# A change to a kernel

A Trainium2 kernel in raw Bass. Each change is traced through the code before it is run; then its result is given, and at the end why.

## The inputs

From the reference program:

~~~python
D_MODEL = 1024
BATCH = 1
SEQ = 256
DEPTH = 1
LRU_WIDTH = 512
LRU_BLOCKS = 8
LRU_BD = LRU_WIDTH // LRU_BLOCKS
LRU_C = 8.0
CONV_W = 4
DIFF_HEADS = 4
DIFF_HD = 64
DIFF_QBLK = 128
SWA_HEADS = 8
SWA_KV_HEADS = 2
SWA_GROUP = SWA_HEADS // SWA_KV_HEADS
SWA_HD = 64
WINDOW = 128
SWA_BLK = WINDOW
N_BRANCHES = 3
BRANCH_WIDTH = 512
REL_BUCKETS = 32
REL_MAX_DIST = 128
N_ATTN_HEADS = DIFF_HEADS + SWA_HEADS
N_EXPERTS = 32
TOP_K = 4
D_FF = 1024
SWIGLU_LIMIT = 7.0
SWIGLU_ALPHA = 1.702
MOE_BLK = 128
NORM_EPS = 1e-6
NEG_INF = -1e30
IN_SPLITS = (LRU_WIDTH, LRU_WIDTH,
             DIFF_HEADS * 2 * DIFF_HD, DIFF_HEADS * 2 * DIFF_HD, DIFF_HEADS * 2 * DIFF_HD,
             SWA_HEADS * SWA_HD, SWA_KV_HEADS * SWA_HD, SWA_KV_HEADS * SWA_HD,
             N_BRANCHES * D_MODEL)
IN_WIDTH = sum(IN_SPLITS)
MEM_LEN = 256
SSM_WIDTH = 512
SSM_GROUP = 16
SSM_GROUPS = SSM_WIDTH // SSM_GROUP
SSM_STATE = 64
DSA_HEADS = 8
DSA_HEAD_DIM = 64
IDX_HEADS = 4
IDX_DIM = 64
def setup_inputs(seed=0):
    out = dict(first_inputs(seed))
    for name, value in second_inputs(seed + 1).items():
        if name != "x":
            out[name + "_2"] = value
    return out
def setup_inputs(seed=0):
    import zlib
    import numpy as np
    out = dict(_drawn_inputs(seed))
    spreads = {}
    factors = {'norm_mix': 3.009,
     'lru_ba': 8.0,
     'lru_bx': 8.0,
     'diff_qnorm': 3.5,
     'diff_knorm': 8.0,
     'diff_subln': 3.221,
     'swa_qnorm': 6.079,
     'swa_knorm': 4.982,
     'swa_sinks': 5.72,
     'b1': 4.225,
     'b2': 5.015,
     'g_mem_2': 8.0,
     'lam_re_2': 200.0,
     'c_re_2': 175.616,
     'g_q_2': 30.292,
     'g_k_2': 28.281,
     'g_qm_2': 8.0,
     'g_km_2': 8.0,
     'b_expert_2': 34.092,
     'lam_im_2': 64.0,
     'log_dt_2': 64.0,
     'b_re_2': 64.0,
     'b_im_2': 64.0,
     'c_im_2': 64.0,
     'w_glu_2': 4.536,
     'g_ffn_2': 6.79,
     'b_group_2': 8.0}
    for name, (base, spread) in spreads.items():
        noise = np.random.default_rng([zlib.crc32(name.encode()), seed]).standard_normal(out[name].shape)
        drawn = base * np.exp(spread * noise) if base else spread * noise
        out[name] = jnp.asarray(drawn.astype(out[name].dtype))
    for name, factor in factors.items():
        out[name] = (out[name] * factor).astype(out[name].dtype)
    return out
~~~

## The kernel

This version passes the check below. Parts that the changes do not touch are left out, as marked.

~~~python
import math
from contextlib import ExitStack
import numpy as np
import concourse.bass as bass
from concourse import mybir
ALU = mybir.AluOpType
ACT = mybir.ActivationFunctionType
F32 = mybir.dt.float32
I32 = mybir.dt.int32
AX = mybir.AxisListType.X
NSLOT = 7
SLOT = 4096
# ... lines 13 to 21 left out
ALL = (0, 1, 2, 3, 4, 5, 6, 7)
# ... lines 23 to 42 left out
class Queue:
    def __init__(self, e, sem):
        self.e, self.sem, self.n, self.met = e, sem, 0, {}
    def wait_ge(self, sem, value):
        if self.met.get(id(sem), 0) < value:
            self.e.wait_ge(sem, value)
            self.met[id(sem)] = value
    @property
    def own(self):
        self.wait_ge(self.sem, self.n)
        return self.e
    def __call__(self, ins):
        ins.then_inc(self.sem, 1)
        self.n += 1
        return self.n
    def mark(self):
        return (self.sem, self.n)
def bc(ap, axis, shape):
    return ap.unsqueeze(axis).to_broadcast(shape)
def kpn(w):
    return w.rearrange("(k p) n -> p k n", p=128)
# ... lines 64 to 72 left out
def build(nc, a, out, ctx):
# ... lines 74 to 80 stand in the diff
                 for i in range(2)]
    s_pb, s_bb = sem("s_pb"), sem("s_bb")
    ring = ctx.enter_context(nc.sbuf_tensor("ring", [128, NSLOT * SLOT], F32))
    ar = ctx.enter_context(nc.sbuf_tensor("ar", [128, 24400], F32))
    small = ctx.enter_context(nc.sbuf_tensor("small", [128, 128], F32))
    psum = ctx.enter_context(nc.psum_tensor("ps", [128, 4096], F32))
    banks = [psum[:, 512 * i:512 * i + 512] for i in range(8)]
    gd = nc.dram_tensor("bias_rows", (12, 384), F32).ap()
    pe, act, dve, pool, got, wts, slot, bank = (Marks(0) for _ in range(8))
    read = Marks((s_pe, 0))
    tables = (pe, act, dve, pool, got, wts, slot, bank, read)
    def A(off, *shape, part=None):
        n = int(np.prod(shape))
        return cut(ar[:, off:off + n] if part is None else ar[part[0]:part[1], off:off + n], shape)
    def RG_(i, off, *shape):
        n = int(np.prod(shape))
        return cut(ring[:, i * SLOT + off:i * SLOT + off + n], shape)
    def ps(*name):
        return banks[bank[name if len(name) > 1 else name[0]]]
# ... lines 100 to 102 left out
    X, XN, HT, Y, GMo, GFo, KMTo, VMo, CST, VCo, COL = (
        10832, 12880, 14928, 16976, 19024, 20048, 21072, 22096, 23120, 23760, 23888)
    XV, XNV, YV = A(X, 2, 1024), A(XN, 2, 1024), A(Y, 2, 1024)
    HV = A(HT, 8, 256)
    GM, GF = A(GMo, 1024), A(GFo, 1024)
    KMT, VM = A(KMTo, 4, 256), A(VMo, 2, 512)
    ident, j8, ones, iota, upper = (A(CST + 128 * i, 128) for i in range(5))
    VC = A(VCo, 128)
    CMB, RK, CO_, CNI = A(COL, 2, 32), A(COL + 64, 2, 32), A(COL + 128, 2, 32), A(COL + 192, 32)
    CB = A(COL, 8, 32)
    V2, WI = A(COL, 2, 64), A(COL + 128, 2, 4)
    col_at = [COL + 256]
    def cols(*shape):
        o = col_at[0]
        col_at[0] += int(np.prod(shape))
        assert col_at[0] <= COL + 512
        return A(o, *shape)
    b_router, sinks, nsink, mod = cols(32), cols(8), cols(8), cols(2, 16)
    A1, A2, cc, sp, spt, halfb = cols(8), cols(8), cols(8), cols(4), cols(4), cols(8)
# ... lines 122 to 139 stand in the diff
            ("sqn", a["swa_qnorm"][0:1, :], 1), ("skn", a["swa_knorm"][0:1, :], 1)]
    for name, _, n in vecs:
        rows[name] = row_at[0]
        row_at[0] += n
    NROW = row_at[0]
    vcol = lambda name, i=0, n=1: VC[:, rows[name] + i:rows[name] + i + n]
    VR = A(0, 128)
# ... lines 147 to 153 stand in the diff
    WA, WX = A(WAXo, 4, 128), A(WAXo + 512, 4, 128)
    B2 = A(8960, 1024, part=(0, 32))
# ... lines 156 to 159 left out
    KM, KMJ = RG_(5, 2048, 2, 512), RG_(5, 3072, 2, 512)
    R, GRT = RG_(6, 0, 12, 256), RG_(6, 3072, 4, 256)
    QT, KT = A(XN, 4, 256), A(XN + 1024, 4, 256)
# ... lines 163 to 165 left out
    MEMT = A(Y, 8, 256)
# ... lines 167 to 204 left out
    MSK, RL, VAL, SCO = A(GMo + 960, 2, 256), A(8192, 4, 256), A(GMo + 1472, 256), A(GMo + 1728, 256)
# ... lines 206 to 210 left out
    E40, R40, EX = A(10160, 2, 40), A(10384, 2, 40), A(10320, 2, 32)
# ... lines 212 to 217 stand in the diff
        held, turn, count = [None] * NSLOT, {}, [0] * NSLOT
        def fetch(name, src, *shape, lane):
            k = turn.get(lane, 0)
            turn[lane] = k + 1
            i = lane[k % len(lane)]
            if held[i] is not None:
                q.wait_ge(done, pe[("free",) + held[i]])
            q.e.dma_start(RG_(i, 0, *shape), src).then_inc(sems[i], 16)
            count[i] += 16
            held[i] = tag + name
            slot[tag + name], wts[tag + name] = i, count[i]
        return fetch
# ... lines 230 to 262 stand in the diff
            fetch((name,), w_in2[:, :, c0:c0 + n], 8, n, lane=d2)
# ... lines 264 to 279 left out
        for tb in range(2):
            q.wait_ge(s_dve, dve["out", tb])
            q.e.dma_start(out[0, 128 * tb:128 * tb + 128, :], XV[:, tb, :]).then_inc(s_out, 16)
        q.wait_ge(s_out, 32)
    class Tensor:
        def __init__(self, t, sems, tag=()):
            self.t, self.sems, self.tag, self.held, self.turn = t, sems, tag, {}, {}
        def claim(self, *name, lane=ALL):
            name = name if len(name) > 1 else name[0]
            k = self.turn.get(lane, 0)
            self.turn[lane] = k + 1
            i = lane[k % len(lane)]
            if i in self.held:
                self.t.wait_ge(*read[self.held[i]])
            self.held[i] = name
            bank[name] = i
            return banks[i]
        def weights(self, *name):
            name = self.tag + name
            self.t.wait_ge(self.sems[slot[name]], wts[name])
            return slot[name]
        def free(self, *name):
            pe[("free",) + self.tag + name] = self.t.n
        def sums(self, o, pairs):
            for i, (l, r) in enumerate(pairs):
                ins = self.t.e.matmul(o, l, r, start=(i == 0), stop=(i == len(pairs) - 1))
            return self.t(ins)
# ... lines 307 to 311 left out
    def tensor(t):
# ... lines 313 to 316 left out
        tensor_past1(t)
# ... lines 318 to 390 stand in the diff
            pe[name, k] = t(ins)
    def proj_f(t, w, name):
        W = RG_(w.weights(name), 0, 8, 512)
# ... lines 394 to 397 left out
    def proj_r(t, w, name, n):
        W = RG_(w.weights(name), 0, 8, n)
        for tb in range(2):
# ... lines 401 to 403 left out
    def gate_half(t, w, blk, i):
        c, tb, half = i // 4, i // 2 % 2, i % 2
        if half == 0:
            w.claim("gate", blk, c, tb, lane=FILL)
        W = RG_(w.weights("gate", blk, c), 0, 8, 512)
        b = ps("gate", blk, c, tb)
# ... lines 410 to 426 left out
        pe["pt", blk, u] = t(ins)
# ... lines 428 to 436 stand in the diff
        t.wait_ge(s_wa, got["wa"])
# ... lines 438 to 443 left out
        proj_r(t, w, "sq", 512)
# ... lines 445 to 450 stand in the diff
        turned(t, w, "sqT", SQ, 4)
# ... lines 452 to 456 left out
        t.wait_ge(s_g, 32)
        def scores(u):
# ... lines 459 to 461 left out
            for i in range(2):
                r = slice(64 * i, 64 * i + 64)
                if u < 8:
                    q, k, bias = QT[r, n, TB(tb)], KT[r, n, 0:nk], R[:, n, 256 - nk:256]
                else:
                    q, k, bias = SQT[r, n, TB(tb)], KT2[r, n // 2, 0:nk], R[:, 4 + 2 * n + i, 256 - nk:256]
# ... lines 468 to 485 left out
        for s in range(18):
# ... lines 487 to 490 left out
                turn_p(t, w, 1, u, (0,) if u < 8 else (0, 1), u // 4 % 2 + 1)
# ... lines 492 to 497 stand in the diff
        for n in order:
            t.wait_ge(s_dve, dve["branch", blk, n])
            for h in range(2):
                W = RG_(w.weights(name, n, h), 0, 4, 512)
# ... lines 502 to 504 left out
                w.free(name, n, h)
# ... lines 506 to 514 stand in the diff
            for h in range(2):
                b = w.claim("wo", blk, tb, h)
# ... lines 517 to 522 stand in the diff
        n, met = q.n, dict(q.met)
# ... lines 524 to 527 left out
        with q.e.Else():
            q.e.wait_ge(q.sem, n)
            q.e.nop().then_inc(q.sem, q.n - n)
    def tensor_route(t, w, m, W, n, cap):
        b = w.claim("rt", m)
        t.wait_ge((s_rt, s_r2)[m - 1], got["rt", m])
        for tb in range(2):
            pe["rt", m, tb] = w.sums(b[:, 64 * tb:64 * tb + n], [(HV[:, k, TB(tb)], W[:, k, :]) for k in range(8)])
        for k in range(0, 8, 2):
            b = w.claim("rows", m, k)
            for i in range(2):
# ... lines 539 to 546 stand in the diff
    def gather(t, w, m, u, lane):
# ... lines 548 to 553 left out
        t.wait_ge(s_act, act["rows", m])
# ... lines 555 to 559 left out
    def spread(t, w, m, u, lane):
# ... lines 561 to 567 left out
        if m == 1:
# ... lines 569 to 574 stand in the diff
        tensor_route(t, w, 1, WR1, 32, 128)
        b = w.claim("ct")
        t.wait_ge(s_dve, dve["cmb", 1])
# ... lines 578 to 589 stand in the diff
        gather(t, w, 1, 0, TL1)
        for u in range(NE):
# ... lines 592 to 594 left out
            def layer1(b, n, arrive):
                W = []
# ... lines 597 to 607 left out
            def layer2(b, n, arrive):
                for s in range(4):
                    if arrive and s % 2 == 0:
                        w.weights("w2", u, s // 2)
                    W = RG_(slot["w2", u, s // 2], 0, 2, 2, 1024)
# ... lines 613 to 656 left out
    def tensor_dense2(t, w):
# ... lines 658 to 662 left out
        t.wait_ge(s_ssm, got["lam"])
# ... lines 664 to 669 left out
        for i in range(2):
# ... lines 671 to 676 left out
            t.wait_ge(s_bc, got["bc"])
# ... lines 678 to 760 left out
        W = RG_(w.weights("glu"), 0, 4, 512)
# ... lines 762 to 978 left out
        for tb in range(2):
            dve["out", tb] = v(v.own.tensor_tensor(XV[:, tb, :], XV[:, tb, :], YV[:, tb, :], ALU.add))
    def mean_root(v, ss, width, name):
        dve["ms", name] = v(v.own.tensor_scalar(ss, ss, 1.0 / width, 1e-6, ALU.mult, ALU.add))
        v.wait_ge(s_act, act["root", name])
    def scaled_rows(v, dst, src, r):
        for tb in range(2):
            n = v(v.own.tensor_scalar(dst[:, tb, :], src[:, tb, :], r[:, tb:tb + 1], None, ALU.mult))
        return n
    def features(v, name, dst, A_, B_):
        for k in range(8):
            v.wait_ge(s_pe, pe[name, k])
            b = ps(name, k)[:, 0:256]
            if B_ is None:
                n = v(v.own.tensor_scalar(dst[:, k, :], b, A_[:, k:k + 1], None, ALU.mult))
            else:
                n = v(v.own.tensor_scalar(dst[:, k, :], b, A_[:, k:k + 1], B_[:, k:k + 1], ALU.mult, ALU.add))
            read[name, k] = v.mark()
        dve[name] = n
    def turned_v(v, name, dst, n, gain, after=None):
        for c in range(n):
            v.wait_ge(s_pe, pe[name, c] if after is None else after)
# ... lines 1001 to 1007 stand in the diff
        read["gs"] = v.mark()
# ... lines 1009 to 1073 stand in the diff
        v(v.own.tensor_scalar(sp, vcol("lam", 0, 4), -1.0, 0.0, ALU.mult, ALU.max))
# ... lines 1075 to 1089 left out
    def vector_weights(v, blk, u, nk, sink):
# ... lines 1091 to 1096 left out
            n = v(v.own.tensor_scalar(p[:, i, 0:nk], p[:, i, 0:nk], st[:, 6 + i:7 + i], None, ALU.mult))
# ... lines 1098 to 1103 stand in the diff
            v(v.own.tensor_scalar(x, XR[:, c, :], vcol("conv_w", 12 + c), vcol("conv_b", c), ALU.mult, ALU.add))
# ... lines 1105 to 1111 left out
        v(v.own.scalar_tensor_tensor(out=XR, in0=XR, scalar=1.0, in1=bc(sp, 2, [128, 4, 256]),
                                     op0=ALU.add, op1=ALU.mult))
        dve["rg"] = v.n
        v(v.own.scalar_tensor_tensor(out=XC, in0=IG, scalar=1.0, in1=XC, op0=ALU.add, op1=ALU.mult))
        v.wait_ge(s_act, act["aa"])
        v(v.own.tensor_tensor(IG, AA, AA, ALU.mult))
        dve["mult"] = v(v.own.scalar_tensor_tensor(out=XR, in0=IG, scalar=1.0, in1=XR, op0=ALU.add, op1=ALU.mult))
# ... lines 1119 to 1129 left out
        mean_root(v, nrm[:, 0:52], 64.0, "qk")
# ... lines 1131 to 1136 stand in the diff
        dve["sk2"] = v(v.own.tensor_copy(SK2.rearrange("p b (k d w) -> p (b k) d w", k=2, d=2),
# ... lines 1138 to 1149 left out
                dve["branch", 1, 0] = v(v.own.tensor_tensor(XR, XR, GRT, ALU.mult))
        for s in range(18):
# ... lines 1152 to 1168 left out
            if s >= 2:
# ... lines 1170 to 1175 left out
                else:
# ... lines 1177 to 1182 stand in the diff
        v(v.own.tensor_reduce(nrm[:, 0:8], j3, AX, ALU.add))
        mean_root(v, nrm[:, 0:8], 128.0, "od")
        v(v.own.reciprocal(nrm[:, 0:8], nrm[:, 0:8]))
# ... lines 1186 to 1192 stand in the diff
                o = XV[:, tb, HALF(h)]
# ... lines 1194 to 1196 left out
    def vector_merge(v, blk, name, order, between):
        first = order[0]
        for n in order:
            for h in range(2):
                v.wait_ge(s_act, act["gate", blk, 5])
# ... lines 1202 to 1212 left out
        dve["mg", blk] = v.n
# ... lines 1214 to 1219 stand in the diff
        v(v.own.tensor_scalar(CO_, rk, float(cap), None, ALU.is_ge))
        v(v.own.tensor_tensor(CO_, CO_, CMB, ALU.mult))
        v(v.own.scalar_tensor_tensor(out=RK, in0=rk, scalar=1.0, in1=SEL, op0=ALU.add, op1=ALU.mult))
# ... lines 1223 to 1262 left out
    def vector_moe1(v):
        v.wait_ge(s_act, act["sq", "x1"])
# ... lines 1265 to 1270 stand in the diff
        v.wait_ge(s_b, got["b"])
        b = ps("rt", 1)[:, 0:128].rearrange("p (b n) -> p b n", b=2)[:, :, 0:32]
        v(v.own.tensor_tensor(E[:, :, 0:32], b, bc(b_router, 1, [128, 2, 32]), ALU.add))
        read["rt", 1] = v.mark()
        for tb in range(2):
            v(v.own.max(TOP[:, tb, :], E[:, tb, :]))
        dve["nm", 1] = v(v.own.tensor_scalar(NM, TOP[:, :, 0], -1.0, None, ALU.mult))
        v(v.own.memset(TOP[:, :, 4:8], LOW))
        for tb in range(2):
# ... lines 1280 to 1283 left out
        v(v.own.tensor_reduce(SM, CMB, AX, ALU.add))
# ... lines 1285 to 1299 stand in the diff
        dve["banks"] = dve_n
        for u in range(NE):
            for n in range(4):
                M = TM[n % 2]
# ... lines 1304 to 1328 left out
    def vector_dense2(v):
        for tb in range(2):
            v(v.own.tensor_tensor(YV[:, tb, :], YV[:, tb, :], GF, ALU.mult))
            dve["x2", tb] = v(v.own.tensor_tensor(XV[:, tb, :], XV[:, tb, :], YV[:, tb, :], ALU.add))
        v.wait_ge(s_act, act["sq", "x2"])
# ... lines 1334 to 1351 left out
        v.wait_ge(s_pos, got["pos"])
        v(v.own.tensor_copy(PR, PRI.bitcast(I32)))
        own = KD
        v(v.own.tensor_tensor(own, PR.rearrange("p (b q) -> p b q", b=2), bc(ident, 1, [128, 2, 128]), ALU.mult))
        v(v.own.tensor_reduce(POS, own, AX, ALU.add))
        for tb in range(2):
# ... lines 1358 to 1431 left out
        def index(tb):
            M = MSK[:, tb, :]
# ... lines 1434 to 1506 left out
        dve["branch", 2, 0] = v(v.own.tensor_tensor(OSS, YG, SGT, ALU.mult))
        vector_merge(v, 2, "up", (2, 1, 0), None)
        for tb in range(2):
# ... lines 1510 to 1514 left out
    def vector_moe2(v):
        v.wait_ge(s_act, act["sq", "x3"])
# ... lines 1517 to 1522 left out
        v.wait_ge(s_pe, pe["rt", 2, 1])
        v.wait_ge(s_r2, got["rt", 2])
        b = ps("rt", 2)[:, 0:128].rearrange("p (b n) -> p b n", b=2)[:, :, 0:36]
# ... lines 1526 to 1528 left out
        for tb in range(2):
            v(v.own.max(T8[:, tb, :], E16[:, tb, :]))
        dve["nm", 2] = v(v.own.tensor_scalar(NM, T8[:, :, 0], -1.0, None, ALU.mult))
        v(v.own.memset(T8[:, :, 1:8], LOW))
        for tb in range(2):
# ... lines 1534 to 1540 left out
        for tb in range(2):
            v(v.own.max(T8[:, tb, :], E40[:, tb, :]))
        v.wait_ge(s_act, act["gg"])
        dve["nm", 3] = v(v.own.tensor_scalar(NM, T8[:, :, 0], -1.0, None, ALU.mult))
        v(v.own.reciprocal(GG, GS2))
        v(v.own.memset(T8[:, :, 2:8], LOW))
        for tb in range(2):
# ... lines 1548 to 1583 left out
    def root(s, ss, name):
        s.wait_ge(s_dve, dve["ms", name])
        act["root", name] = s(s.own.activation(ss, ss, ACT.Sqrt))
    def squares(s, name, src, junk, ss):
        for tb in range(2):
            n = s(s.own.activation(junk[:, tb, :], src[:, tb, :], ACT.Square, accum_out=ss[:, tb:tb + 1]))
# ... lines 1590 to 1598 stand in the diff
               (sinks, a["swa_sinks"][0:1, :].partition_broadcast(128))]
# ... lines 1600 to 1612 stand in the diff
            for hf in range(2):
                r = slice(64 * hf, 64 * hf + 64)
# ... lines 1615 to 1641 stand in the diff
                n = s(s.own.activation(dst[:, tb, :], ps("kv", h, tb)[:, :], ACT.Copy))
# ... lines 1643 to 1649 stand in the diff
# ... lines 1650 to 1652 left out
    def scalar_gate(s, blk, g):
        c, tb = g // 2, g % 2
        s.wait_ge(s_pe, pe["gate", blk, c, tb])
        n = s(s.own.activation(GATE[c][:, tb, :], ps("gate", blk, c, tb)[:, :], ACT.Tanh, scale=0.5))
# ... lines 1657 to 1677 left out
    def scalar_mt(s, blk):
        for k in range(8):
            s.wait_ge(s_pe, pe[f"mt{blk}", k])
# ... lines 1681 to 1683 left out
    def scalar_dense1(s):
# ... lines 1685 to 1704 left out
        for tb in range(2):
# ... lines 1706 to 1714 left out
        s.wait_ge(s_g, 32)
# ... lines 1716 to 1730 left out
        for tb in range(2):
# ... lines 1732 to 1736 left out
        for dst, src in ((PRI.bitcast(I32), a["positions_2"][0:1, :].partition_broadcast(128)),
                         (GQ, a["g_q_2"][0:1, :].partition_broadcast(128)),
                         (GK, a["g_k_2"][0:1, :].partition_broadcast(128)), (INV, a["consts"][:, 1408:1440])):
            s.e.dma_start(dst, src).then_inc(s_pos, 16)
# ... lines 1741 to 1744 left out
            b = ps("rows", m, k)
# ... lines 1746 to 1770 left out
    def scalar_moe1(s):
# ... lines 1772 to 1774 left out
        for tb in range(2):
# ... lines 1776 to 1779 left out
        for u in range(NE):
            for n in range(4):
                M = TM[n % 2]
# ... lines 1783 to 1811 left out
        for tb in range(2):
# ... lines 1813 to 1824 left out
        for C, nm in ((CR, "c_re_2"), (CI, "c_im_2")):
# ... lines 1826 to 1851 left out
        for tb in range(2):
# ... lines 1853 to 1907 left out
        for tb in range(2):
# ... lines 1909 to 1915 left out
        for tb in range(2):
# ... lines 1917 to 1920 left out
        for tb in range(2):
# ... lines 1922 to 2037 left out
~~~

## The check

Each version is built for the chip and then run in the instruction-level simulator with its race detector on. The run must end, and the outputs must be finite and agree with the reference within bounds. A version can fail by a data race, a semaphore race, a deadlock, NaN or inf, wrong values, a read of memory that it has not written, or a refusal by the build. The simulator fills memory that was never written with NaN and refuses most reads of bytes that still belong to an earlier tile.

## Change 1, to the kernel above

~~~diff
--- before.py
+++ after.py
@@ -74,7 +74,8 @@
     sem = lambda name: ctx.enter_context(nc.semaphore(name))
     s_pe, s_act, s_dve, s_pool = (sem(n) for n in ("s_pe", "s_act", "s_dve", "s_pool"))
     s_w = [sem(f"s_w{i}") for i in range(NSLOT)]
-    s_x, s_c, s_vr, s_b, s_gb, s_g, s_wa = (sem(n) for n in ("s_x", "s_c", "s_vr", "s_b", "s_gb", "s_g", "s_wa"))
+    s_x, s_c, s_c2, s_cv, s_vr, s_b, s_gb, s_g, s_wa = (
+        sem(n) for n in ("s_x", "s_c", "s_c2", "s_cv", "s_vr", "s_b", "s_gb", "s_g", "s_wa"))
     s_rt, s_b1, s_b2, s_pos, s_ssm, s_bc, s_r2, s_out = (
         sem(n) for n in ("s_rt", "s_b1", "s_b2", "s_pos", "s_ssm", "s_bc", "s_r2", "s_out"))
     past_sems = [[sem(f"p{n}{i}") for n in ("pe", "act", "dve")] + [[sem(f"pw{i}_{j}") for j in range(NSLOT)]]
@@ -122,18 +123,20 @@
     lam, g8, ssx, rx = cols(4), cols(1), cols(2), cols(2)
     ssm_, rm = cols(2), cols(2)
     POS = cols(2)
+    cg = cols(16)
+    craw, gmem = cg[:, 0:8], cg[:, 8:16]
     st_ = [small[:, 16 * i:16 * i + 16] for i in range(2)]
     nrm = small[:, 32:92]
     FLG = [small[:, 100 + 2 * i:102 + 2 * i] for i in range(2)]
     rows, row_at = {}, [0]
     r8 = lambda v: v.rearrange("(c p) -> c p", p=128)
-    vecs = [("c", r8(a["c"][0]), 8), ("b_ada0", r8(a["b_ada"][0, 0:2048]), 16),
+    vecs = [("b_ada0", r8(a["b_ada"][0, 0:2048]), 16),
             ("b_ada3", r8(a["b_ada"][0, 3072:5120]), 16), ("norm_mix", r8(a["norm_mix"][0]), 8),
             ("norm_ffn", r8(a["norm_ffn"][0]), 8),
             ("conv_w", a["conv_w"][0].rearrange("t (c p) -> (t c) p", p=128), 16),
             ("conv_b", r8(a["conv_b"][0]), 4), ("ba", r8(a["lru_ba"][0]), 4), ("bx", r8(a["lru_bx"][0]), 4),
             ("lam", r8(a["lru_lambda"][0]), 4), ("g_mix", r8(a["g_mix_2"][0]), 8),
-            ("g_mem", r8(a["g_mem_2"][0]), 8), ("g_ffn", r8(a["g_ffn_2"][0]), 8),
+            ("g_ffn", r8(a["g_ffn_2"][0]), 8),
             ("d_skip", r8(a["d_skip_2"][0]), 4), ("subln", r8(a["diff_subln"][0]), 1),
             ("g_qm", r8(a["g_qm_2"][0]), 1), ("g_km", r8(a["g_km_2"][0]), 1),
             ("dqn", a["diff_qnorm"][0:1, :], 1), ("dkn", a["diff_knorm"][0:1, :], 1),
@@ -147,7 +150,8 @@
     OH, MK, GS, REL = A(128, 384, part=(0, 32)), A(512, 384, part=(0, 12)), A(896, 384, part=(0, 12)), A(
         1280, 12, part=(0, 32))
     LAMV, LJ = A(1296, 4, 64), A(1552, 2, 64)
-    MR = [A(1680 + 128 * i, 128) for i in range(2)]
+    CGR = A(8704, 128, part=(0, 16))
+    MR = [A(8448 + 128 * i, 128) for i in range(2)]
     GATE = [A(1024 * c, 2, 512) for c in range(6)]
     ODT, OST = A(6144, 4, 256), A(7168, 4, 256)
     WR1, SK, SV, WAXo = A(8192, 8, 32), A(9216, 2, 128), A(9472, 2, 128), 9728
@@ -212,6 +216,7 @@
     w_in, w_in2 = kpn(a["w_in"][0]), kpn(a["w_in_2"][0])
     w_ada = kpn(a["w_ada"][0])
     wkv = kpn(a["w_mem_kv_2"][0])
+    LATE = {1: (2, 1), 5: (3, 0), 9: (3, 1)}
     HALF = lambda h: slice(512 * h, 512 * h + 512)
     TB = lambda tb: slice(128 * tb, 128 * tb + 128)
     def fetcher(q, sems, done, tag=()):
@@ -230,33 +235,47 @@
     def sync(q):
         fetch = fetcher(q, s_w, s_pe)
         d1 = (0, 1, 2, 3)
-        for p in range(6):
-            if p == 2:
-                fetch(("mem",), a["mem_2"][0].rearrange("(b p) d -> p b d", p=128), 2, 1024, lane=d1)
-                for h in range(2):
-                    fetch(("kv", h), wkv[:, :, HALF(h)], 8, 512, lane=d1)
+        def ada(p, h):
+            fetch(("ada", p, h), w_ada[:, :, 1024 * p + 512 * h:1024 * p + 512 * h + 512], 8, 512, lane=d1)
+        def gate(c):
+            fetch(("gate", 1, c), w_in[:, :, 3328 + 512 * c:3840 + 512 * c], 8, 512, lane=d1)
+        def branch(n):
             for h in range(2):
-                fetch(("ada", p, h), w_ada[:, :, 1024 * p + 512 * h:1024 * p + 512 * h + 512], 8, 512, lane=d1)
+                fetch(("br", n, h), kpn(a["w_branch"][0, n])[:, :, HALF(h)], 4, 512, lane=d1)
+        fetch(("mem",), a["mem_2"][0].rearrange("(b p) d -> p b d", p=128), 2, 1024, lane=d1)
+        for h in range(2):
+            fetch(("kv", h), wkv[:, :, HALF(h)], 8, 512, lane=d1)
+        for p in range(2):
+            for h in range(2):
+                ada(p, h)
         for name, c0, n in (("xr", 0, 512), ("gr", 512, 512), ("dq", 1024, 512), ("dk", 1536, 512),
                             ("dv", 2048, 512), ("sq", 2560, 512), ("skv", 3072, 256)):
             fetch((name,), w_in[:, :, c0:c0 + n], 8, n, lane=d1)
-        for c in range(6):
-            fetch(("gate", 1, c), w_in[:, :, 3328 + 512 * c:3840 + 512 * c], 8, 512, lane=d1)
-        for n in (0, 2, 1):
-            for h in range(2):
-                fetch(("br", n, h), kpn(a["w_branch"][0, n])[:, :, HALF(h)], 4, 512, lane=d1)
+        for c, part in ((0, (2, 0)), (1, (2, 1)), (2, (3, 0)), (3, (3, 1))):
+            gate(c)
+            ada(*part)
+        gate(4)
+        gate(5)
+        branch(0)
+        branch(2)
+        ada(4, 0)
+        branch(1)
+        ada(4, 1)
         for h in range(2):
             fetch(("wo", 1, h), kpn(a["w_out"][0])[:, :, HALF(h)], 8, 512, lane=d1)
+        ada(5, 0)
+        ada(5, 1)
+        m1 = (4, 5, 6, 0, 1, 2, 3)
         q.wait_ge(s_pe, pe["br", 1, 1, 1])
         q.wait_ge(s_dve, dve["od"])
         for u in range(NE):
             w1, w2 = a["w1"][0, u], a["w2"][0, u]
             for c in range(4):
                 fetch(("w1", u, c), w1[256 * c:256 * c + 256, :].rearrange("(p r) n -> p r n", r=2), 2, 2048,
-                      lane=ALL[:7])
+                      lane=m1)
             for g in range(2):
                 fetch(("w2", u, g), w2[512 * g:512 * g + 512, :].rearrange("(s p r) n -> p s r n", s=2, r=2),
-                      2, 2, 1024, lane=ALL[:7])
+                      2, 2, 1024, lane=m1)
         sync_past1(q)
         d2 = (0, 1, 2)
         for name, c0, n in (("u", 0, 512), ("q2", 512, 512), ("kqi", 1024, 452), ("qm", 1476, 512)):
@@ -318,73 +337,60 @@
         tensor_dense2(t, w)
         tensor_moe2(t, w)
         tensor_past2(t)
+    def tensor_ada(t, w, p, h, lane=ALL):
+        W = RG_(w.weights("ada", p, h), 0, 8, 512)
+        b = w.claim("ada", p, h, lane=lane)
+        t.wait_ge(s_dve, dve["cb"])
+        for k in range(8):
+            for j in range(4):
+                ins = t.e.matmul(b[32 * j:32 * j + 32, 0:128], CB[:, k, :], W[:, k, TB(j)], start=(k == 0),
+                                 stop=(k == 7))
+        pe["ada", p, h] = t(ins)
+        w.free("ada", p, h)
+    def tensor_ada_out(t, w, p, h, lane=ALL):
+        b = w.claim("mod", p, h, lane=lane)
+        t.wait_ge(s_dve, dve["mr", p, h])
+        if p in (2, 5):
+            for j in range(4):
+                ins = t.e.matmul(b[:, TB(j)], ident[:, 32 * j:32 * j + 1].to_broadcast([128, 128]), MR[h],
+                                 start=True, stop=True)
+            pe["mod", p, h] = t(ins)
+        else:
+            pe["mod", p, h] = t(t.e.transpose(b[:, 0:128], MR[h], ident))
     def tensor_start(t, w):
         e = t.e
-        t.wait_ge(s_c, 32)
+        t.wait_ge(s_c, 16)
+        t.wait_ge(s_cv, 32)
+        b = w.claim("cg")
+        pe["cg"] = t(e.transpose(b[:, 0:16], CGR, ident[0:16, 0:16]))
+        MX = RG_(w.weights("mem"), 0, 2, 1024)
+        t.wait_ge(s_dve, dve["mn"])
+        for k in range(8):
+            b = w.claim("mt", k)
+            for tb in range(2):
+                ins = e.transpose(b[:, TB(tb)], MX[:, tb, TB(k)], ident)
+            pe["mt", k] = t(ins)
+        w.free("mem")
+        t.wait_ge(s_dve, dve["mt"])
+        for h in range(2):
+            W = RG_(w.weights("kv", h), 0, 8, 512)
+            for tb in range(2):
+                b = w.claim("kv", h, tb)
+                pe["kv", h, tb] = w.sums(b[:, :], [(MEMT[:, k, TB(tb)], W[:, k, :]) for k in range(8)])
+            w.free("kv", h)
+        t.wait_ge(s_vr, got["vr"])
+        b = w.claim("vc")
+        pe["vc"] = t(e.transpose(b[:, 0:NROW], VR[0:NROW, :], ident[0:NROW, 0:NROW]))
         t.wait_ge(s_b, got["b"])
         b = w.claim("gs")
         pe["gs"] = w.sums(b[0:12, 0:384], [(REL, OH)])
-        t.wait_ge(s_vr, got["vr"])
-        b = w.claim("vc")
-        pe["vc"] = t(e.transpose(b[:, 0:NROW], VR[0:NROW, :], ident[0:NROW, 0:NROW]))
-        def ada(p, h):
-            i = w.weights("ada", p, h)
-            W = RG_(i, 0, 8, 512)
-            b = w.claim("ada", p, h)
-            t.wait_ge(s_dve, dve["cb"])
-            for k in range(8):
-                for j in range(4):
-                    ins = e.matmul(b[32 * j:32 * j + 32, 0:128], CB[:, k, :], W[:, k, TB(j)],
-                                   start=(k == 0), stop=(k == 7))
-            pe["ada", p, h] = t(ins)
-            w.free("ada", p, h)
-        def ada_out(p, h):
-            b = w.claim("mod", p, h)
-            t.wait_ge(s_dve, dve["mr", p, h])
-            if p in (2, 5):
-                for j in range(4):
-                    ins = e.matmul(b[:, TB(j)], ident[:, 32 * j:32 * j + 1].to_broadcast([128, 128]), MR[h],
-                                   start=True, stop=True)
-                pe["mod", p, h] = t(ins)
-            else:
-                pe["mod", p, h] = t(e.transpose(b[:, 0:128], MR[h], ident))
-        def memory():
-            MX = RG_(w.weights("mem"), 0, 2, 1024)
-            t.wait_ge(s_dve, dve["mn"])
-            for k in range(8):
-                b = w.claim("mt", k)
-                for tb in range(2):
-                    ins = e.transpose(b[:, TB(tb)], MX[:, tb, TB(k)], ident)
-                pe["mt", k] = t(ins)
-            w.free("mem")
-        def memory_kv():
-            t.wait_ge(s_dve, dve["mt"])
-            for h in range(2):
-                W = RG_(w.weights("kv", h), 0, 8, 512)
-                for tb in range(2):
-                    b = w.claim("kv", h, tb)
-                    pe["kv", h, tb] = w.sums(b[:, :], [(MEMT[:, k, TB(tb)], W[:, k, :]) for k in range(8)])
-                w.free("kv", h)
-        def memory_keys():
-            t.wait_ge(s_dve, dve["km"])
-            for c in range(4):
-                b = w.claim("kmt", c)
-                for tb in range(2):
-                    ins = e.transpose(b[:, TB(tb)], KM[:, tb, TB(c)], ident)
-                pe["kmt", c] = t(ins)
-        chunks = [(p, h) for p in range(6) for h in range(2)]
+        chunks = [(p, h) for p in range(2) for h in range(2)]
         for n, (p, h) in enumerate(chunks):
-            ada(p, h)
+            tensor_ada(t, w, p, h)
             if n:
-                ada_out(*chunks[n - 1])
-            if n == 3:
-                memory()
-                memory_kv()
-            if n == 7:
-                memory_keys()
-        ada_out(*chunks[-1])
-    def tensor_features(t, w, name, src=None):
-        for k in range(8):
+                tensor_ada_out(t, w, *chunks[n - 1])
+    def tensor_features(t, w, name, src=None, ks=range(8)):
+        for k in ks:
             b = w.claim(name, k)
             for tb in range(2):
                 ins = t.e.transpose(b[:, TB(tb)], (XNV if src is None else src)[:, tb, TB(k)], ident)
@@ -428,9 +434,17 @@
     def tensor_dense1(t, w):
         e = t.e
         t.wait_ge(s_dve, dve["xn"])
-        tensor_features(t, w, "h1")
+        tensor_features(t, w, "h1", ks=range(4))
+        tensor_ada_out(t, w, 1, 1)
+        tensor_features(t, w, "h1", ks=range(4, 8))
         t.wait_ge(s_dve, dve["h1"])
         proj_f(t, w, "xr")
+        t.wait_ge(s_dve, dve["km"])
+        for c in range(4):
+            b = w.claim("kmt", c)
+            for tb in range(2):
+                ins = e.transpose(b[:, TB(tb)], KM[:, tb, TB(c)], ident)
+            pe["kmt", c] = t(ins)
         proj_f(t, w, "gr")
         proj_r(t, w, "dq", 512)
         proj_r(t, w, "dk", 512)
@@ -445,6 +459,7 @@
         proj_r(t, w, "skv", 256)
         for i in range(4):
             gate_half(t, w, 1, i)
+        tensor_ada(t, w, 2, 0)
         t.wait_ge(s_dve, dve["qkn"])
         turned(t, w, "qT", DQ, 4)
         turned(t, w, "kT", DK, 4)
@@ -492,6 +507,12 @@
             gate_half(t, w, 1, 6 + s)
             if s >= 2:
                 values(s - 2)
+            if s == 0:
+                tensor_ada_out(t, w, 2, 0, (7,))
+            if s in (1, 5, 9):
+                tensor_ada(t, w, *LATE[s], (7,))
+            if s in (2, 6, 10):
+                tensor_ada_out(t, w, *LATE[s - 1], (7,))
         tensor_merge(t, w, 1, "br", {0: XR, 1: ODT, 2: OST}, (0, 2, 1))
         tensor_out(t, w, 1)
     def tensor_merge(t, w, blk, name, srcs, order):
@@ -506,9 +527,13 @@
             if blk == 1 and n == 2:
                 t.wait_ge(s_dve, dve["od"])
                 turned(t, w, "odT", OTK, 4)
+                tensor_ada(t, w, 4, 0)
     def tensor_out(t, w, blk):
         t.wait_ge(s_dve, dve["mg", blk])
         tensor_features(t, w, f"mt{blk}", MG)
+        if blk == 1:
+            tensor_ada_out(t, w, 4, 0)
+            tensor_ada(t, w, 4, 1)
         t.wait_ge(s_act, act["mt", blk])
         W = [RG_(w.weights("wo", blk, h), 0, 8, 512) for h in range(2)]
         for tb in range(2):
@@ -517,6 +542,8 @@
                 pe["wo", blk, tb, h] = w.sums(b[:, :], [(MT[:, k, TB(tb)], W[h][:, k, :]) for k in range(8)])
                 if tb == 1:
                     w.free("wo", blk, h)
+                if blk == 1 and tb == 0 and h == 0:
+                    tensor_ada_out(t, w, 4, 1)
     TL1, TL2, HL, YL = (4, 5, 6), (3, 4, 5), (0, 1, 2), (6, 7)
     flag = lambda u: CNI.bitcast(I32)[0:1, u:u + 1]
     def either(q, u, limit, body):
@@ -539,8 +566,11 @@
                 for tb in range(2):
                     ins = t.e.transpose(b[:, TB(2 * tb + i)], HV[:, k + i, TB(tb)], ident)
             pe["rows", m, k] = t(ins)
+        if m == 1:
+            tensor_ada(t, w, 5, 1)
         t.wait_ge(s_dve, dve["sel", m])
         b = w.claim("rk", m)
+        t.wait_ge(s_c2, 16)
         w.sums(b[:, 0:32], [(upper, SEL[:, 0, :])])
         w.sums(b[:, 32:64], [(upper, SEL[:, 1, :]), (ones, SEL[:, 0, :])])
         pe["rk", m] = w.sums(b[:, 64:96], [(ones, SEL[:, 0, :]), (ones, SEL[:, 1, :])])
@@ -569,6 +599,7 @@
             either(t, u, 64, lambda: block(1))
     def tensor_moe1(t, w):
         e = t.e
+        tensor_ada(t, w, 5, 0)
         t.wait_ge(s_dve, dve["xn2"])
         tensor_features(t, w, "h2")
         t.wait_ge(s_dve, dve["h2"])
@@ -578,12 +609,14 @@
         for tb in range(2):
             ins = e.transpose(b[0:32, TB(tb)], CMB[:, tb, :], ident)
         pe["ct"] = t(ins)
+        tensor_ada_out(t, w, 5, 0)
         t.wait_ge(s_dve, dve["ct"])
         t.wait_ge(s_b2, 16)
         for tb in range(2):
             for h in range(2):
                 b = w.claim("y0", tb, h)
                 pe["y0", tb, h] = w.sums(b[:, :], [(CT[:, TB(tb)], B2[:, HALF(h)])])
+        tensor_ada_out(t, w, 5, 1)
         t.wait_ge(s_dve, dve["banks"])
         t.wait_ge(s_dve, dve["flag", 1])
         t.wait_ge(s_b1, 16)
@@ -1001,7 +1034,54 @@
             k = v(v.own.tensor_scalar(dst[:, c, :], ps(name, c)[:, 0:256], gain, None, ALU.mult))
             read[name, c] = v.mark()
         return k
+    def vector_ada(v, p, h):
+        v.wait_ge(s_pe, pe["ada", p, h])
+        dve["mr", p, h] = v(v.own.tensor_copy(MR[h], ps("ada", p, h)[:, 0:128]))
+        read["ada", p, h] = v.mark()
+    def vector_ada_out(v, p, h):
+        v.wait_ge(s_pe, pe["mod", p, h])
+        b = ps("mod", p, h)
+        if p in (2, 5):
+            v.wait_ge(s_gb, 32)
+            g = (GM if p == 2 else GF)[:, HALF(h)]
+            v(v.own.tensor_tensor(g, b[:, :], g, ALU.add))
+        else:
+            c = (p % 3) * 8 + 4 * h
+            v(v.own.tensor_tensor(mod[:, p // 3, c:c + 4], b[:, 0:128:32],
+                                  vcol("b_ada0" if p < 3 else "b_ada3", c, 4), ALU.add))
+        read["mod", p, h] = v.mark()
+    def vector_scale(v, A_, nm, p):
+        v(v.own.scalar_tensor_tensor(out=A_, in0=mod[:, p, 8:16], scalar=1.0, in1=vcol(nm, 0, 8),
+                                     op0=ALU.add, op1=ALU.mult))
     def vector_start(v):
+        v.wait_ge(s_pe, pe["cg"])
+        dve["cg"] = v(v.own.tensor_copy(cg, ps("cg")[:, 0:16]))
+        read["cg"] = v.mark()
+        v.wait_ge(s_act, act["c"])
+        v(v.own.scalar_tensor_tensor(out=cc, in0=cc, scalar=1.0, in1=craw, op0=ALU.add, op1=ALU.mult))
+        v(v.own.tensor_scalar(cc, cc, 0.5, None, ALU.mult))
+        dve["cb"] = v(v.own.tensor_copy(CB, bc(cc, 2, [128, 8, 32])))
+        MX = RG_(slot["mem",], 0, 2, 1024)
+        v.wait_ge(s_act, act["sq", "mem"])
+        mean_root(v, ssm_, 1024.0, "mem")
+        v(v.own.reciprocal(rm, ssm_))
+        dve["mn"] = scaled_rows(v, MX, MX, rm)
+        features(v, "mt", MEMT, gmem, None)
+        v.wait_ge(s_act, act["sq", "x"])
+        mean_root(v, ssx, 1024.0, "x")
+        v(v.own.reciprocal(rx, ssx))
+        dve["xn"] = scaled_rows(v, XNV, XV, rx)
+        v.wait_ge(s_act, act["kv"])
+        k3, j3 = (z.rearrange("p b (h w) -> p (b h) w", w=128) for z in (KM, KMJ))
+        ss = nrm[:, 0:8]
+        v(v.own.tensor_tensor(j3, k3, k3, ALU.mult))
+        v(v.own.tensor_reduce(ss, j3, AX, ALU.add))
+        mean_root(v, ss, 128.0, "km")
+        v(v.own.reciprocal(ss, ss))
+        dve["km"] = v(v.own.tensor_tensor(k3, k3, bc(ss, 2, [128, 8, 128]), ALU.mult))
+        v.wait_ge(s_pe, pe["vc"])
+        dve["vc"] = v(v.own.tensor_copy(VC[:, 0:NROW], ps("vc")[:, 0:NROW]))
+        read["vc"] = v.mark()
         v.wait_ge(s_b, got["b"])
         v.wait_ge(s_pe, pe["gs"])
         dve["gs"] = v(v.own.tensor_tensor(GS, ps("gs")[0:12, 0:384], MK, ALU.add))
@@ -1009,65 +1089,14 @@
         v(v.own.tensor_scalar(nsink, sinks, -1.0, None, ALU.mult))
         v(v.own.tensor_tensor(LJ, LAMV[:, 0:4:2, :], LAMV[:, 1:4:2, :], ALU.mult))
         dve["lam"] = v(v.own.tensor_reduce(lam[:, 0:2], LJ, AX, ALU.add))
-        v.wait_ge(s_pe, pe["vc"])
-        dve["vc"] = v(v.own.tensor_copy(VC[:, 0:NROW], ps("vc")[:, 0:NROW]))
-        read["vc"] = v.mark()
-        v.wait_ge(s_act, act["c"])
-        v(v.own.scalar_tensor_tensor(out=cc, in0=cc, scalar=1.0, in1=vcol("c", 0, 8), op0=ALU.add, op1=ALU.mult))
-        v(v.own.tensor_scalar(cc, cc, 0.5, None, ALU.mult))
-        dve["cb"] = v(v.own.tensor_copy(CB, bc(cc, 2, [128, 8, 32])))
-        v.wait_ge(s_act, act["sq", "x"])
-        mean_root(v, ssx, 1024.0, "x")
-        v(v.own.reciprocal(rx, ssx))
-        dve["xn"] = scaled_rows(v, XNV, XV, rx)
-        def memory_rows():
-            MX = RG_(slot["mem",], 0, 2, 1024)
-            v.wait_ge(s_act, act["sq", "mem"])
-            mean_root(v, ssm_, 1024.0, "mem")
-            v(v.own.reciprocal(rm, ssm_))
-            dve["mn"] = scaled_rows(v, MX, MX, rm)
-        def memory_keys():
-            v.wait_ge(s_act, act["kv"])
-            k3, j3 = (z.rearrange("p b (h w) -> p (b h) w", w=128) for z in (KM, KMJ))
-            ss = nrm[:, 0:8]
-            v(v.own.tensor_tensor(j3, k3, k3, ALU.mult))
-            v(v.own.tensor_reduce(ss, j3, AX, ALU.add))
-            mean_root(v, ss, 128.0, "km")
-            v(v.own.reciprocal(ss, ss))
-            dve["km"] = v(v.own.tensor_tensor(k3, k3, bc(ss, 2, [128, 8, 128]), ALU.mult))
-        def ada(p, h):
-            v.wait_ge(s_pe, pe["ada", p, h])
-            dve["mr", p, h] = v(v.own.tensor_copy(MR[h], ps("ada", p, h)[:, 0:128]))
-            read["ada", p, h] = v.mark()
-        def ada_out(p, h):
-            v.wait_ge(s_pe, pe["mod", p, h])
-            b = ps("mod", p, h)
-            if p in (2, 5):
-                v.wait_ge(s_gb, 32)
-                g = (GM if p == 2 else GF)[:, HALF(h)]
-                v(v.own.tensor_tensor(g, b[:, :], g, ALU.add))
-            else:
-                c = (p % 3) * 8 + 4 * h
-                v(v.own.tensor_tensor(mod[:, p // 3, c:c + 4], b[:, 0:128:32],
-                                      vcol("b_ada0" if p < 3 else "b_ada3", c, 4), ALU.add))
-            read["mod", p, h] = v.mark()
-        chunks = [(p, h) for p in range(6) for h in range(2)]
+        chunks = [(p, h) for p in range(2) for h in range(2)]
         for n, (p, h) in enumerate(chunks):
-            ada(p, h)
+            vector_ada(v, p, h)
             if n:
-                ada_out(*chunks[n - 1])
-            if n == 1:
-                memory_rows()
-            if n == 3:
-                features(v, "mt", MEMT, vcol("g_mem", 0, 8), None)
-            if n == 5:
-                memory_keys()
-            if n == 7:
-                turned_v(v, "kmt", KMT, 4, vcol("g_km"))
-        ada_out(*chunks[-1])
-        for A_, nm, p in ((A1, "norm_mix", 0), (A2, "norm_ffn", 1)):
-            v(v.own.scalar_tensor_tensor(out=A_, in0=mod[:, p, 8:16], scalar=1.0, in1=vcol(nm, 0, 8),
-                                         op0=ALU.add, op1=ALU.mult))
+                vector_ada_out(v, *chunks[n - 1])
+        vector_ada_out(v, *chunks[-1])
+        vector_scale(v, A1, "norm_mix", 0)
+    def vector_constants(v):
         v(v.own.tensor_scalar(halfb, vcol("ba", 0, 8), 0.5, None, ALU.mult))
         dve["halfb"] = v.n
         v.wait_ge(s_act, act["spt"])
@@ -1098,6 +1127,8 @@
         dve["p", blk, u] = n
     def vector_dense1(v):
         features(v, "h1", HV, A1, mod[:, 0, 0:8])
+        vector_constants(v)
+        turned_v(v, "kmt", KMT, 4, vcol("g_km"))
         for c in range(4):
             v.wait_ge(s_act, act["xr", c])
             x = XC[:, c, :]
@@ -1131,6 +1162,7 @@
         v(v.own.reciprocal(nrm[:, 0:52], nrm[:, 0:52]))
         v(v.own.tensor_tensor(DQK, DQK, bc(nrm[:, 0:32], 2, [128, 32, 64]), ALU.mult))
         dve["qkn"] = v(v.own.tensor_tensor(sq3, sq3, bc(nrm[:, 32:48], 2, [128, 16, 64]), ALU.mult))
+        vector_ada(v, 2, 0)
         v(v.own.tensor_tensor(sk3, sk3, bc(nrm[:, 48:52], 2, [128, 4, 64]), ALU.mult))
         turned_v(v, "qT", QT, 4, vcol("dqn"))
         turned_v(v, "kT", KT, 4, vcol("dkn"))
@@ -1177,6 +1209,12 @@
                     v(v.own.tensor_copy(OST[:, n, TB(tb)], b))
                 read["pv", 1, u] = v.mark()
             recurrence(s)
+            if s == 0:
+                vector_ada_out(v, 2, 0)
+            if s in (1, 5, 9):
+                vector_ada(v, *LATE[s])
+            if s in (2, 6, 10):
+                vector_ada_out(v, *LATE[s - 1])
         dve["branch", 1, 2] = v.n
         o3, j3 = (z.rearrange("p b (h w) -> p (b h) w", w=128) for z in (OTK, RG_(5, 2048, 2, 512)))
         v(v.own.tensor_tensor(j3, o3, o3, ALU.mult))
@@ -1186,7 +1224,12 @@
         dve["od"] = v(v.own.tensor_tensor(o3, o3, bc(nrm[:, 0:8], 2, [128, 8, 128]), ALU.mult))
         def turn_od():
             dve["branch", 1, 1] = turned_v(v, "odT", ODT, 4, g8)
+            vector_ada(v, 4, 0)
         vector_merge(v, 1, "br", (0, 2, 1), turn_od)
+        vector_ada_out(v, 4, 0)
+        vector_ada(v, 4, 1)
+        vector_ada_out(v, 4, 1)
+        vector_scale(v, A2, "norm_ffn", 1)
         for tb in range(2):
             for h in range(2):
                 v.wait_ge(s_pe, pe["wo", 1, tb, h])
@@ -1214,6 +1257,8 @@
     def vector_ranks(v, m, cap):
         v(v.own.tensor_scalar(SEL, CMB, 0.0, None, ALU.not_equal))
         dve["sel", m] = v.n
+        if m == 1:
+            vector_ada(v, 5, 1)
         v.wait_ge(s_pe, pe["rk", m])
         b = ps("rk", m)
         rk = b[:, 0:64].rearrange("p (b n) -> p b n", b=2)
@@ -1265,6 +1310,7 @@
         mean_root(v, ssx, 1024.0, "x1")
         v(v.own.reciprocal(rx, ssx))
         dve["xn2"] = scaled_rows(v, XNV, XV, rx)
+        vector_ada(v, 5, 0)
         features(v, "h2", HV, A2, mod[:, 1, 0:8])
         v(v.own.memset(E, LOW))
         v.wait_ge(s_pe, pe["rt", 1, 1])
@@ -1285,15 +1331,18 @@
         v(v.own.reciprocal(SM, SM))
         dve["cmb", 1] = v(v.own.tensor_tensor(CMB, CMB, bc(SM, 2, [128, 2, 32]), ALU.mult))
         vector_ranks(v, 1, 128)
+        v.wait_ge(s_c2, 16)
         vector_select(v, 1, 0)
         v.wait_ge(s_pe, pe["ct"])
         dve["ct"] = v(v.own.tensor_copy(CT, ps("ct")[0:32, 0:256]))
         read["ct"] = v.mark()
+        vector_ada_out(v, 5, 0)
         for tb in range(2):
             for h in range(2):
                 v.wait_ge(s_pe, pe["y0", tb, h])
                 v(v.own.tensor_copy(YV[:, tb, HALF(h)], ps("y0", tb, h)[:, :]))
                 read["y0", tb, h] = v.mark()
+        vector_ada_out(v, 5, 1)
         v.wait_ge(s_act, act["rows", 1])
         for i in (1, 2, 3):
             dve_n = v(v.own.memset(banks[i][:, :], 0.0))
@@ -1590,9 +1639,26 @@
         act["sq", name] = n
     def scalar_start(s):
         e = s.e
+        e.dma_start(CGR[0:8, :], r8(a["c"][0])).then_inc(s_cv, 16)
+        e.dma_start(CGR[8:16, :], r8(a["g_mem_2"][0])).then_inc(s_cv, 16)
+        e.dma_start(A(CST, 384), a["consts"][:, 0:384]).then_inc(s_c, 16)
         e.dma_start(XV, a["x"][0].rearrange("(b p) d -> p b d", p=128)).then_inc(s_x, 16)
-        e.dma_start(A(CST, 384), a["consts"][:, 0:384]).then_inc(s_c, 16)
-        e.dma_start(A(CST + 384, 256), a["consts"][:, 1152:1408]).then_inc(s_c, 16)
+        s.wait_ge(s_dve, dve["cg"])
+        act["c"] = s(s.own.activation(cc, craw, ACT.Tanh, scale=0.5))
+        MX = RG_(slot["mem",], 0, 2, 1024)
+        s.wait_ge(s_w[slot["mem",]], wts["mem",])
+        squares(s, "mem", MX, YV, ssm_)
+        root(s, ssm_, "mem")
+        k = 0
+        for name, src, n in vecs:
+            width = 64 if name in ("dqn", "dkn", "sqn", "skn") else 128
+            for o in range(0, 128, width):
+                e.dma_start(VR[rows[name]:rows[name] + n, o:o + width], src).then_inc(s_vr, 16)
+                k += 16
+        got["vr"] = k
+        s.wait_ge(s_x, 16)
+        squares(s, "x", XV, XNV, ssx)
+        root(s, ssx, "x")
         few = [(REL, a["rel_bias"]), (OH, a["consts"][0:32, 384:768]), (MK, a["consts"][0:12, 768:1152]),
                (b_router, a["b_router"][0:1, :].partition_broadcast(128)),
                (LAMV, a["diff_lambda"][0:1].partition_broadcast(128)),
@@ -1600,13 +1666,6 @@
         for dst, src in few:
             e.dma_start(dst, src).then_inc(s_b, 16)
         got["b"] = 16 * len(few)
-        k = 0
-        for name, src, n in vecs:
-            width = 64 if name in ("dqn", "dkn", "sqn", "skn") else 128
-            for o in range(0, 128, width):
-                e.dma_start(VR[rows[name]:rows[name] + n, o:o + width], src).then_inc(s_vr, 16)
-                k += 16
-        got["vr"] = k
         s.wait_ge(s_pool, pool["wax"])
         k = 0
         for W, nm in ((WA, "lru_wa"), (WX, "lru_wx")):
@@ -1615,27 +1674,6 @@
                 e.dma_start(W[r, :, r], a[nm][0].rearrange("(c h) i j -> h i c j", h=2)[hf]).then_inc(s_wa, 16)
                 k += 16
         got["wa"] = k
-        for i, g in ((2, GM), (5, GF)):
-            e.dma_start(g, a["b_ada"][0:1, 1024 * i:1024 * i + 1024].partition_broadcast(128)).then_inc(s_gb, 16)
-        e.dma_start(WR1, kpn(a["w_router"][0])).then_inc(s_rt, 16)
-        got["rt", 1] = 16
-        s.wait_ge(s_x, 16)
-        squares(s, "x", XV, XNV, ssx)
-        s.wait_ge(s_dve, dve["gs"])
-        e.dma_start(gd, GS).then_inc(s_g, 16)
-        s.wait_ge(s_dve, dve["vc"])
-        act["c"] = s(s.own.activation(cc, vcol("c", 0, 8), ACT.Tanh, scale=0.5))
-        s(s.own.activation(spt, vcol("lam", 0, 4), ACT.Abs))
-        s(s.own.activation(spt, spt, ACT.Exp, scale=-1.0))
-        s(s.own.activation(lam[:, 0:2], lam[:, 0:2], ACT.Exp))
-        act["spt"] = s(s.own.activation(spt, spt, ACT.Ln, bias=1.0))
-        root(s, ssx, "x")
-        s.wait_ge(s_g, 16)
-        e.dma_start(R, bass.AP(gd.tensor, 0, [[1, 128], [384, 12], [1, 256]])).then_inc(s_g, 16)
-        MX = RG_(slot["mem",], 0, 2, 1024)
-        s.wait_ge(s_w[slot["mem",]], wts["mem",])
-        squares(s, "mem", MX, YV, ssm_)
-        root(s, ssm_, "mem")
         for h, dst in ((0, KM), (1, VM)):
             for tb in range(2):
                 s.wait_ge(s_pe, pe["kv", h, tb])
@@ -1643,7 +1681,21 @@
                 read["kv", h, tb] = s.mark()
             if h == 0:
                 act["kv"] = n
-        root(s, nrm[:, 0:8], "km")
+                root(s, nrm[:, 0:8], "km")
+        s.wait_ge(s_dve, dve["vc"])
+        s(s.own.activation(spt, vcol("lam", 0, 4), ACT.Abs))
+        s(s.own.activation(spt, spt, ACT.Exp, scale=-1.0))
+        s.wait_ge(s_dve, dve["lam"])
+        s(s.own.activation(lam[:, 0:2], lam[:, 0:2], ACT.Exp))
+        act["spt"] = s(s.own.activation(spt, spt, ACT.Ln, bias=1.0))
+        e.dma_start(gd, GS).then_inc(s_g, 16)
+        for i, g in ((2, GM), (5, GF)):
+            e.dma_start(g, a["b_ada"][0:1, 1024 * i:1024 * i + 1024].partition_broadcast(128)).then_inc(s_gb, 16)
+        e.dma_start(WR1, kpn(a["w_router"][0])).then_inc(s_rt, 16)
+        got["rt", 1] = 16
+        e.dma_start(A(CST + 384, 256), a["consts"][:, 1152:1408]).then_inc(s_c2, 16)
+        s.wait_ge(s_g, 16)
+        e.dma_start(R, bass.AP(gd.tensor, 0, [[1, 128], [384, 12], [1, 256]])).then_inc(s_g, 16)
     def scalar_rows(s, name, dst, n=512):
         for tb in range(2):
             s.wait_ge(s_pe, pe[name, tb])
~~~

### Trace

1. Hunks in order.
 - Semaphores: `s_c2`, `s_cv` added.
 - Columns: `cg = cols(16)`, with `craw` and `gmem` as its halves. `c` and `g_mem` leave `vecs`.
 - `MR` moves from 1680 to 8448; `CGR` is new at 8704, partitions 0 to 15.
 - `LATE` table. `sync` reorders the ring: mem, kv, ada 0 and 1 first, ada 2 to 5 spread among the gates, branches and `wo`; lane `m1` starts at slot 4.
 - `tensor_ada` and `tensor_ada_out` become functions of their own; `tensor_start` is reordered.
 - Dense1 on TensorE: `h1` is split around `mod 1,1`, `kmt` moves, and late ada chunks run in the loop, merge and out.
 - `tensor_route`: ada(5,1) after "rows", plus a wait on `s_c2`. `tensor_moe1`: ada(5,0) and two ada_outs.
 - VectorE: matching moves. ScalarE: DMAs and activations reordered.

2. Columns. Printed `cols` calls: 32+8+8+32 = 80, then 8+8+8+4+4+8 = 40, then 4+1+2+2 = 9, 2+2, 2, 16. The total is 151 of 256, so the assert holds.

3. `MR` and `CGR`. `WR1 = A(8192, 8, 32)` ends at 8448. `MR` takes 8448 to 8704, `CGR` 8704 to 8832, `B2` starts at 8960 and `SK` at 9216. `OST` ends at 8192. Among the printed names nothing overlaps. The old place, 1680, lay in `GATE[1]`, which explains the move. Lines 156 to 159 are left out.

4. First use of `craw`. ScalarE issues both `CGR` DMAs on `s_cv` (32) and consts on `s_c` (16). TensorE waits for both and transposes to `pe["cg"]`; VectorE copies to `cg` as `dve["cg"]`; ScalarE waits and writes `cc`; VectorE waits `act["c"]` and writes `CB`. The 16x128 input with a 16x16 identity is legal. Closed by those waits.

5. Start order: can the engines block one another? ScalarE runs squares and root of mem, then of x, then the kv copies with root km. VectorE asks mem, mt, x, kv, km in that order. TensorE does mem, kv 0, kv 1, `vc`, `gs`, ada. `root(s, nrm..., "km")` sits between kv 0 and kv 1; VectorE needs only `act["kv"]` before it. `mod 1,1` is issued by TensorE in dense1. The "h1" claims around it: the start makes 20 claims, through `mod 1,0` on bank 5 (cg on 0, eight mt, four kv, vc, gs, four ada, three mod: 22 in all, so the last is index 21, bank 5). Then h1 0 to 3 take 6, 7, 0, 1, `mod 1,1` takes 2, h1 4 to 7 take 3, 4, 5, 6. Only h1,7 waits on a read of h1,0, and VectorE can reach that since `mod 1,1` is already issued. The count of 20 above should read 22; the banks stand. No cycle.

6. Moved ScalarE reads. `lam` exp now follows `s.wait_ge(s_dve, dve["lam"])`, which is later on VectorE than `gs`, so the `gd` store of `GS` is covered too. `spt` waits for `dve["vc"]`. Closed.

7. Ring slots on lane d1 (four slots): mem 0, kv 1 and 2, ada00 3, ada01 0, ada10 1, ada11 2, xr 3, gr 0, dq 1, dk 2, dv 3, sq 0, skv 1, gate0 2, ada20 3, gate1 0, ada21 1, gate2 2, ada30 3, gate3 0, ada31 1, gate4 2, gate5 3, br 0/1/2/3, ada40 0, br1 1/2, ada41 3, wo 0/1, ada50 2, ada51 3. TensorE consumption: gate1 ends at s=1 (half 7), where ada21 runs; gate2 ends at s=5 with ada30; gate3 ends at s=9 with ada31. That is the fetch order. ada40 runs after branch 2, ada41 before `wo`. Every refill waits on a `free` already reachable. m1 starts 4, 5, 6, 0, 1 and then w2 takes 2, 3, waiting for the frees of ada50 and ada51. No hang.

8. `MR` reuse. At s=0 TensorE reads MR[0] for `mod 2,0`; at s=1 VectorE writes MR[1]; at s=5 MR[0] is written after VectorE waited `pe["mod",2,0]` at s=0. Chunks 4,0 and 4,1 alternate, and 5,0 and 5,1 use MR[0] and MR[1]. Closed. Whether lane (7,) meets `FILL` or the score lanes rests on left-out lines, though `claim` waits for the holder's read.

9. The stationary operand of every late chunk: `CB[:, k, :]`. `CB = A(COL, 8, 32)` covers columns COL to COL+256. The same area holds `CMB = A(COL, 2, 32)` at COL to COL+64, `RK` at +64, `CO_` at +128, `CNI` at +192. In the old code all twelve ada chunks finished before dense1. Question: is any chunk now read after `CMB` is written?
 ada(5,0) stands first in `tensor_moe1`. VectorE waits on `pe["ada",5,0]` in `vector_ada(v, 5, 0)` before the h2 features, so every later `CMB` write follows it. Closed for 5,0.

10. ada(5,1). TensorE order: rt matmuls (`pe["rt",1,1]`), four "rows" groups, `tensor_ada(t, w, 5, 1)`, then `t.wait_ge(s_dve, dve["sel", m])`. VectorE order: wait `pe["rt",1,1]`, write E, TOP, NM, reduce `CMB` into SM, `dve["cmb",1] = ... tensor_tensor(CMB, CMB, bc(SM...))`, then `SEL`, and only then `vector_ada(v, 5, 1)`, which waits on `pe["ada",5,1]`. So `CMB` is rewritten with nothing requiring ada(5,1) to have finished. For k=0 and 1 the matmuls read exactly COL to COL+64.
 Could something order them indirectly? VectorE's waits in between are `pe["rt",1,1]`, `s_b`, and, in left-out lines 1280 to 1283, presumably an activation. ScalarE could at most follow "rows", which precedes ada(5,1) on TensorE. In the other direction TensorE's waits before the matmuls are `wts` of the slot, the bank claim, and `dve["cb"]`, long met; a claim waits for the read of an older holder, no later than "rt" or "rows" banks, before `CMB` is complete. The Trainium skill's architecture page says engines run in parallel and synchronize only through semaphores, and none joins this pair.

11. The consequence in values: if the write lands first, CB chunks 0 and 1 hold router weights and half of the block-5 modulation is wrong. The detector reports an unordered read and write of the same SBUF bytes whichever comes first.

12. Remaining places. `s_c2` is waited before `upper` on TensorE and again on VectorE before `vector_select`. `GM` and `GF` bias DMAs are guarded by `s_gb` 32. `A2` is formed after mod 4,1 and before h2. These hold.

13. Weighing: the only fault found is the TensorE read of `CB` in ada(5,1) against the VectorE writes of `CMB` on the same columns; it lacks an order on every schedule. Wrong values would be its secondary effect. The forecast is a data race in SBUF.

Verdict before the run: it fails with a data race (chance of passing: 4 in 100).

### Result

The version failed with a data race.

~~~text
RaceCondition: Single-core race (core 0)
WRITE(ar) without proper synchronization with prior op READ(ar) which is PE instruction #1011, but this WRITE is only synchronized with PE instructions through #1007.
Prior Instruction I-2341 :  PE Matmult out=[dt.float32@ps_set+393216:[[4096, 32], [1, 128]]] in=[dt.float32@ring_set+12672:[[28672, 128], [1, 128]], dt.float32@ar_set+23888:[[24400, 128], [1, 32]]] start_tensor_calc=True stop_tensor_calc=False tile_size=(128, 32) tile_position=(0, 96) 
Current Instruction I-31693 : ACT Activation wait:S[s_act]>=133 out=[dt.float32@ar_set+23888:[[24400, 128], [1, 32]]] in=[dt.float32@ar_set+10064:[[24400, 128], [1, 32]], dt.float32@ar_set+10240:[[24400, 128], [1, 1]], 1, 0] func=ActivationFunctionType.Exp  update:S[s_act]++1
~~~

## Trying a fix

Step 10 found it. The READ is ada(5,1)'s k=0, j=3 matmul, PE #1011: `CB` at 23888, ring slot 3. The WRITE is the ACT Exp into `CMB`, synchronized only through #1007. Both halves of ada(5,1) must precede the h2 features.

~~~diff
--- before.py
+++ after.py
@@ -567,6 +567,4 @@
                     ins = t.e.transpose(b[:, TB(2 * tb + i)], HV[:, k + i, TB(tb)], ident)
             pe["rows", m, k] = t(ins)
-        if m == 1:
-            tensor_ada(t, w, 5, 1)
         t.wait_ge(s_dve, dve["sel", m])
         b = w.claim("rk", m)
@@ -601,4 +599,5 @@
         e = t.e
         tensor_ada(t, w, 5, 0)
+        tensor_ada(t, w, 5, 1)
         t.wait_ge(s_dve, dve["xn2"])
         tensor_features(t, w, "h2")
@@ -1258,6 +1257,4 @@
         v(v.own.tensor_scalar(SEL, CMB, 0.0, None, ALU.not_equal))
         dve["sel", m] = v.n
-        if m == 1:
-            vector_ada(v, 5, 1)
         v.wait_ge(s_pe, pe["rk", m])
         b = ps("rk", m)
@@ -1312,4 +1309,5 @@
         dve["xn2"] = scaled_rows(v, XNV, XV, rx)
         vector_ada(v, 5, 0)
+        vector_ada(v, 5, 1)
         features(v, "h2", HV, A2, mod[:, 1, 0:8])
         v(v.own.memset(E, LOW))
~~~

VectorE now waits for ada(5,1) before the h2 features, and the Exp needs the later router maximum, so every `CB` read precedes the `CMB` writes. The claim count stays the same; h2 6 and 7 wait for ada reads already issued. `MR[1]` stays live longer, from 8576 to 8704, where no printed live tile overlaps. A left-out tile or a second hidden race remains the main risk. Chance of passing: 83 in 100.

The patched version passed the check.

The pass confirms that finishing ada(5,1) before the h2 features closes the race; the patched version was not run on a chip. That the Exp "needs the later router maximum" is a guess at left-out lines. The patch cures the fault. It gives up ada(5,1)'s overlap with the router and ranks, and keeps `MR[1]` in use longer. "Must precede the h2 features" is too strict: ada(5,1) must only be finished before the first write of the columns it reads. Its TensorE and VectorE parts could instead stand directly after the h2 features; no run tested that.

## Why change 1 failed

`CMB` lies on the first 64 of the 256 columns of `CB`, so the last read of those columns as `CB` must be ordered before the first write of `CMB`, on whichever engine that write runs. The Trainium skill's architecture page gives the rule: engines synchronize only through semaphores, and unsynced access to the same memory is a hazard.

Before the change all twelve chunks were computed in `tensor_start`, before the router. A chip could read router exponentials as weights (not run).

The trace in hindsight. The forecast was right; steps 9 and 10 decided it. Step 13, "against the VectorE writes of `CMB`": the pair reported first has a ScalarE Exp as its writer, which step 10 met only as "presumably an activation" in left-out lines. Step 7, "w2 takes 2, 3": lane `m1` gives w1 slots 4, 5, 6, 0 and w2 slots 1, 2; slot 3 goes to the next expert's w1. Step 3, "nothing overlaps": `RL = A(8192, 4, 256)` spans 8192 to 9216, over `MR` and `CGR`. The patched version, with the same start order and ring order, ran to the end, which settles the deadlock doubts of steps 5 and 7 for the simulator.

To carry over. When work is moved later in a kernel with hand-placed buffers, check each operand it reads or writes for other names on the same columns, and for every engine whose accesses conflict with the moved one look for an order between the two, direct or through other waits.
